# A change to a kernel

A Trainium2 kernel in Tile for eight cores. Each change is traced through the code before it is run; then its result is given, and at the end why.

## The inputs

From the reference program:

~~~python
D_MODEL = 1024
BATCH = 1
SEQ = 512
DEPTH = 2
GRID_W = 64
ROPE_THETA = 10000.0
ATTN_HEADS = 8
ATTN_KV_HEADS = 2
ATTN_HEAD_DIM = 64
ATTN_WIDTH = ATTN_HEADS * ATTN_HEAD_DIM
KV_WIDTH = ATTN_KV_HEADS * ATTN_HEAD_DIM
Q_BLOCK = 128
CONV_CH = D_MODEL - ATTN_WIDTH
CONV_WIDTH = 31
CONV_PAD = CONV_WIDTH // 2
L0_IN = ATTN_WIDTH + 2 * KV_WIDTH + 2 * CONV_CH
RET_HEADS = 4
RET_KEY_DIM = D_MODEL // RET_HEADS
RET_VAL_DIM = 2 * RET_KEY_DIM
RET_QK_WIDTH = RET_HEADS * RET_KEY_DIM
RET_V_WIDTH = RET_HEADS * RET_VAL_DIM
L1_IN = 2 * RET_QK_WIDTH + 2 * RET_V_WIDTH
RET_CHUNK = 128
FFN_HIDDEN = -(-8 * D_MODEL // (3 * 256)) * 256
DEEPNORM_ALPHA = (2 * DEPTH) ** 0.25
DEEPNORM_BETA = (8 * DEPTH) ** -0.25
LN_EPS = 1e-5
RMS_EPS = 1e-6
kernel_name = 'hybrid_attn_conv_retention_encoder'
~~~

The reference program's inputs, by name, type and shape, before any split over the cores:

~~~text
x: bfloat16 [1, 512, 1024]
l0_w_in: bfloat16 [1024, 1792]
l0_q_norm_g: bfloat16 [64]
l0_k_norm_g: bfloat16 [64]
l0_dw_w: bfloat16 [31, 512]
l0_dw_b: bfloat16 [512]
l0_conv_norm_g: bfloat16 [512]
l0_conv_norm_b: bfloat16 [512]
l0_w_out: bfloat16 [1024, 1024]
l0_ln_mix_g: bfloat16 [1024]
l0_ln_mix_b: bfloat16 [1024]
l0_ffn_w_gate: bfloat16 [1024, 2816]
l0_ffn_w_up: bfloat16 [1024, 2816]
l0_ffn_w_down: bfloat16 [2816, 1024]
l0_ln_ffn_g: bfloat16 [1024]
l0_ln_ffn_b: bfloat16 [1024]
l1_w_in: bfloat16 [1024, 6144]
l1_log_decay_fwd: bfloat16 [4]
l1_log_decay_bwd: bfloat16 [4]
l1_ret_norm_g: bfloat16 [2048]
l1_w_out: bfloat16 [2048, 1024]
l1_ln_mix_g: bfloat16 [1024]
l1_ln_mix_b: bfloat16 [1024]
l1_ffn_w_gate: bfloat16 [1024, 2816]
l1_ffn_w_up: bfloat16 [1024, 2816]
l1_ffn_w_down: bfloat16 [2816, 1024]
l1_ln_ffn_g: bfloat16 [1024]
l1_ln_ffn_b: bfloat16 [1024]
~~~

## The kernel

This version passes the check below.

~~~python
import numpy as np
import ml_dtypes
from concourse import bass, mybir
F32 = mybir.dt.float32
BF = mybir.dt.bfloat16
I32 = mybir.dt.int32
ACT = mybir.ActivationFunctionType
OP = mybir.AluOpType
AX = mybir.AxisListType
A8 = ("core_a", "core_b", "hbm")
G8 = [list(range(8))]
P = 128
ALPHA = 4.0 ** 0.25
LN_EPS = 1e-5
RMS_EPS = 1e-6
def input_shard_spec():
    col = (None, A8)
    row = (A8, None)
    return {
        "l0_ffn_w_gate": col, "l0_ffn_w_up": col, "l0_ffn_w_down": row,
        "l1_ffn_w_gate": col, "l1_ffn_w_up": col, "l1_ffn_w_down": row,
        "l0_dw_w": col, "l0_dw_b": (A8,),
        "l1_ret_norm_g": (A8,),
        "l1_log_decay_fwd": (("core_a", "core_b"),),
        "l1_log_decay_bwd": (("core_a", "core_b"),),
    }
def _angles(head_dim):
    t = np.arange(512)
    axis_dim = head_dim // 2
    inv = 10000.0 ** (-np.arange(0, axis_dim, 2, dtype=np.float64) / axis_dim)
    ang = np.concatenate([(t // 64)[:, None] * inv, (t % 64)[:, None] * inv], axis=-1)
    return ang.T
def kernel(tc, ins, outs):
    nc = tc.nc
    E = mybir.EngineType
    bf = lambda a: np.ascontiguousarray(a).astype(ml_dtypes.bfloat16)
    ang0 = _angles(64).T.reshape(4, 128, 32).transpose(1, 0, 2)
    tab0 = np.stack([np.cos(ang0), np.sin(ang0)], axis=2).astype(np.float32)
    ang1 = _angles(256)
    rope1 = np.stack([np.cos(ang1), np.sin(ang1)], axis=1)
    cmask = np.zeros((128, 64))
    cmask[np.arange(128), np.arange(128) % 64] = 0.5
    cst_d = nc.inline_tensor(bf(np.concatenate([np.eye(128), cmask], axis=1)), name="kconst_bf")
    tab0_d = nc.inline_tensor(np.ascontiguousarray(tab0), name="kconst_r0")
    rope1_d = nc.inline_tensor(bf(rope1), name="kconst_r1")
    x = ins["x"]
    w_in0 = ins["l0_w_in"]
    w_in1 = ins["l1_w_in"]
    kp = "(k p) f -> p k f"
    one = lambda v: v.rearrange("(o f) -> o f", o=1)
    import contextlib
    with contextlib.ExitStack() as st:
        sp = st.enter_context(tc.sbuf_pool(name="acts", bufs=1))
        tp = st.enter_context(tc.sbuf_pool(name="tmp", bufs=2))
        ps = st.enter_context(tc.psum_pool(name="ps", bufs=5))
        ph = st.enter_context(tc.psum_pool(name="ph", bufs=1))
        pss = st.enter_context(tc.psum_pool(name="pss", bufs=2))
        V = nc.vector
        S = nc.scalar
        G = nc.gpsimd
        mixA = sp.tile([64, 8, 64], BF, name="mixA")
        mixC = sp.tile([P, 8, 32], BF, name="mixC")
        ag1 = [sp.tile([P, 8, 8, w], BF, name=f"ag1_{i}") for i, w in enumerate((16, 16, 32))]
        ag2 = [sp.tile([P, 8, 8, w], BF, name=f"ag2_{i}") for i, w in enumerate((16, 16, 32))]
        ag3 = [sp.tile([P, 8, 8, w], BF, name=f"ag3_{i}") for i, w in enumerate((16, 16, 32))]
        rs0 = [sp.tile([P, 8, 256], BF, name=f"rs0_{h}") for h in range(2)]
        rs1 = [sp.tile([P, 8, n], BF, name=f"rs1_{i}") for i, n in enumerate((256, 128, 128))]
        gR = [sp.tile([P, 8, 2, 32], BF, name=f"gR_{h}") for h in range(2)]
        yR = [sp.tile([P, 8, 2, 32], BF, name=f"yR_{h}") for h in range(2)]
        fin = [sp.tile([n, 8, 256], BF, name=f"fin_{i}") for i, n in enumerate((128, 64, 64))]
        xh = [[sp.tile([P, 8, 16], BF, name=f"xh{l}_{i}") for i in range(2)] for l in range(3)]
        q0, q1 = slice(0, 16), slice(16, 32)
        shared = [mixA, mixC, *ag1, *ag2, *ag3, *rs0, *rs1, *gR, *yR, *fin]
        sched = st.enter_context(tc.manual_schedule(engines={E.PE, E.Activation, E.DVE, E.Pool, E.SP}))
        cc = st.enter_context(tc.collective(replica_groups=G8, shared_outs=[b[:] for b in shared], sems=len(shared)))
        semof = {id(b): s for b, s in zip(shared, cc.sems)}
        def send(dst, src_ap, pat, gather):
            kw = {"repeat": pat} if gather else {"rearrange": pat}
            s = semof[id(dst)]
            inc = cc.remote_dma_broadcast_einops(dst[:], src_ap, remote_sem=s, **kw)
            cc.wait_inc(s, inc, acquire=[dst[:]])
        last = [None]
        def mm(out, lhsT, rhs, start, stop):
            last[0] = nc.tensor.matmul(out, lhsT, rhs, start=start, stop=stop)
        def tr(out, in_, idn, **kw):
            last[0] = nc.tensor.transpose(out, in_, idn, **kw)
        DEP = mybir.DependencyInfo(mybir.DependencyClass.Sync, mybir.DependencyReason.DATA)
        bulk = []
        def pump(n=1):
            for _ in range(min(n, len(bulk))):
                d = bulk.pop(0)()
                if last[0] is not None:
                    tc.add_manual_dep(d.ins, last[0].ins.name, DEP, reason="bulk pacing")
        l0cm = tc.sbuf_pool(name="l0", bufs=1)
        l0 = l0cm.__enter__()
        cst = sp.tile([P, 192], BF, name="cst")
        ident = cst[:, 0:128]
        cmaskt = cst[:, 128:192]
        xs = l0.tile([P, 4, 1024], BF, name="xs")
        xo = l0.tile([64, 1024], BF, name="xo")
        wqkv = l0.tile([P, 8, 192], BF, name="wqkv")
        wag = l0.tile([P, 8, 128], BF, name="wag")
        tab0s = l0.tile([P, 4, 2, 32], F32, name="tab0s")
        r1 = sp.tile([P, 2, 512], BF, name="r1")
        vrE = l0.tile([17, 128], BF, name="vrE")
        vrL = sp.tile([82, 128], BF, name="vrL")
        gr = l0.tile([1, 128], BF, name="gr")
        lg = sp.tile([1, 2], BF, name="lg")
        wo0 = l0.tile([P, 8, 1024], BF, name="wo0")
        wz = sp.tile([P, 512], BF, name="wz")
        V.memset(wz[:], 0.0)
        V.memset(vrE[:], 0.0)
        V.memset(vrL[:], 0.0)
        for t in range(4):
            nc.sync.dma_start(out=xs[:, t, :], in_=x[0, t * 128:(t + 1) * 128, :])
        S.dma_start(out=cst[:], in_=cst_d[:, :])
        S.dma_start(out=lg[0:1, 0:1], in_=one(ins["l1_log_decay_fwd"][:]))
        S.dma_start(out=lg[0:1, 1:2], in_=one(ins["l1_log_decay_bwd"][:]))
        pid = nc.sync.partition_id()
        q_ = nc.sync
        q_.dma_start(out=wag[:, :, 0:64], in_=w_in0[:, bass.ds(pid * 64 + 768, 64)].rearrange(kp, p=P))
        q_.dma_start(out=wag[:, :, 64:128], in_=w_in0[:, bass.ds(pid * 64 + 1280, 64)].rearrange(kp, p=P))
        q_.dma_start(out=wqkv[:, :, 0:64], in_=w_in0[:, bass.ds(pid * 64, 64)].rearrange(kp, p=P))
        q_.dma_start(out=wqkv[:, :, 64:128], in_=w_in0[:, bass.ds((pid // 4) * 64 + 512, 64)].rearrange(kp, p=P))
        q_.dma_start(out=wqkv[:, :, 128:192], in_=w_in0[:, bass.ds((pid // 4) * 64 + 640, 64)].rearrange(kp, p=P))
        q_.dma_start(out=tab0s[:], in_=tab0_d[:, :, :, :])
        q_.dma_start(out=xo[0:32, :], in_=x[0, bass.ds(pid * 32, 32), :])
        q_.dma_start(out=xo[32:64, :], in_=x[0, bass.ds(pid * 32 + 256, 32), :])
        wo = ins["l0_w_out"]
        def load_wo0(a, b):
            for u in range(a, b):
                j, b_ = u // 2, 1 - u % 2
                q_.dma_start(out=wo0[b_ * 64:b_ * 64 + 64, 2 * j:2 * j + 2, :],
                             in_=wo[b_ * 512 + j * 128:b_ * 512 + (j + 1) * 128, :].rearrange("(r p) d -> p r d", p=64))
        load_wo0(0, 6)
        for i, n in enumerate(("l0_ln_mix_g", "l0_ln_mix_b", "l0_ln_ffn_g", "l0_ln_ffn_b",
                               "l1_ln_mix_g", "l1_ln_mix_b", "l1_ln_ffn_g", "l1_ln_ffn_b")):
            q_.dma_start(out=vrL[8 * i:8 * i + 8, :], in_=ins[n].rearrange("(a b) -> a b", b=128))
        for a in (0, 64):
            q_.dma_start(out=vrL[64:72, a:a + 64], in_=ins["l0_conv_norm_g"].rearrange("(a b) -> a b", b=64))
            q_.dma_start(out=vrL[72:80, a:a + 64], in_=ins["l0_conv_norm_b"].rearrange("(a b) -> a b", b=64))
        q_.dma_start(out=vrL[80:82, :], in_=ins["l1_ret_norm_g"].rearrange("(a b) -> a b", b=128))
        load_wo0(6, 8)
        ones = sp.tile([P, 256], BF, name="ones")
        conesd = ones[:, 0:128]
        conesv = ones[:, 128:256]
        crow = sp.tile([1, 3, 128], BF, name="crow")
        V.memset(crow[:, 0, :], 1.0)
        V.memset(crow[:, 1, :], 0.375)
        V.memset(crow[:, 2, :], 3.0)
        V.memset(ones[:, 0:128], 1.0 / 1024)
        V.memset(ones[:, 128:256], 1.0 / 512)
        cones2 = l0.tile([P, 128], BF, name="cones2")
        V.memset(cones2[:], 0.0)
        for a in (0, 64):
            V.memset(cones2[a:a + 64, a:a + 64], 1.0 / 512)
        zz = l0.tile([P, 544], BF, name="zz")
        V.memset(zz[:], 0.0)
        G.dma_start(out=gr[:, 0:64], in_=one(ins["l0_q_norm_g"][:]))
        G.dma_start(out=gr[:, 64:128], in_=one(ins["l0_k_norm_g"][:]))
        G.dma_start(out=vrE[0:15, :], in_=ins["l0_dw_w"][0:30, :].rearrange("(i s) c -> i (s c)", s=2))
        G.dma_start(out=vrE[15:16, 0:64], in_=ins["l0_dw_w"][30:31, :])
        for a in (0, 64):
            G.dma_start(out=vrE[16:17, a:a + 64], in_=one(ins["l0_dw_b"][:]))
        def B(out, in_):
            bulk.append(lambda: q_.dma_start(out=out, in_=in_))
        MW = (128, 128, 96)
        def plan_ffn(l):
            wg = sp.tile([P, 8, 352], BF, name="wg", tag="wg")
            wu = sp.tile([P, 8, 352], BF, name="wu", tag="wu")
            wd = sp.tile([P, 3, 1024], BF, name="wd", tag="wd")
            for k in (0, 4):
                for t, n in ((wg, "gate"), (wu, "up")):
                    B(t[:, k:k + 4, :], ins[f"l{l}_ffn_w_{n}"][k * 128:(k + 4) * 128, :].rearrange(kp, p=P))
            d = ins[f"l{l}_ffn_w_down"]
            B(wd[:, 0, :], d[0:128, :])
            B(wd[:, 1, :], d[128:256, :])
            B(wd[0:96, 2, :], d[256:352, :])
            return wg, wu, wd
        def newton(v, n, p0=0, p1=P, fill=()):
            fill = list(fill)
            f = lambda: fill.pop(0)() if fill else None
            mk = lambda nm: tp.tile([P, n], F32, name=nm, tag=f"{nm}{n}")[p0:p1]
            y, e, p, o = mk("nwy"), mk("nwe"), mk("nwp"), mk("nwo")
            V.tensor_scalar(out=y.bitcast(I32), in0=v.bitcast(I32), scalar1=-0.5, scalar2=float(0x5F3759DF),
                            op0=OP.mult, op1=OP.add)
            f()
            V.tensor_tensor(out=e, in0=y, in1=y, op=OP.mult)
            f()
            V.tensor_tensor(out=e, in0=e, in1=v, op=OP.mult)
            f()
            V.scalar_tensor_tensor(out=p, in0=e, scalar=-10.0 / 3.0, in1=e, op0=OP.add, op1=OP.mult)
            f()
            V.scalar_tensor_tensor(out=o, in0=p, scalar=5.0, in1=y, op0=OP.add, op1=OP.mult)
            while fill:
                f()
            return o
        vt = sp.tile([P, 82], F32, name="vt")
        vE = sp.tile([P, 17], F32, name="vE")
        def gc(i, n=32):
            return vt[:, i:i + 8].unsqueeze(2).to_broadcast([P, 8, n])
        vbox = []
        def prep_late():
            pv = pss.tile([P, 82], BF, name="pv", tag="st")
            tr(pv[:], vrL[:], ident[0:82, 0:82])
            vbox.append(pv[:])
        def vt_scale():
            gv = vt[:, 0:64].rearrange("p (l b c) -> p l b c", b=2, c=8)[:, :, 0, :]
            G.tensor_scalar(out=gv, in0=gv, scalar1=0.375, scalar2=None, op0=OP.mult)
            G.tensor_scalar(out=vt[:, 80:82], in0=vt[:, 80:82], scalar1=0.375, scalar2=None, op0=OP.mult)
        def warm(n, pool=pss, tag="st"):
            jk = pool.tile([P, 512], F32, name="jk", tag=tag)
            for _ in range(n):
                nc.tensor.matmul(jk[:], wz[:, 0:128], wz[:], start=True, stop=True)
        tw = l0.tile([1, 2], F32, name="tw")
        S.activation(out=tw[:], in_=crow[:, 0, 0:2], func=ACT.Exp)
        grb = l0.tile([P, 2, 2, 32], F32, name="grb")
        grn = l0.tile([P, 2, 32], F32, name="grn")
        Ct = l0.tile([P, 4, 2, 2, 32], F32, name="Ct")
        Sn = l0.tile([P, 4, 2, 2, 32], F32, name="Sn")
        diag = l0.tile([P, 16, 64], BF, name="diag")
        lgb = l0.tile([P, 2], F32, name="lgb")
        Dt = sp.tile([P, 896], BF, name="Dt")
        dl = l0.tile([P, 896], F32, name="dl")
        dn = l0.tile([P, 896], F32, name="dn")
        idA = sp.tile([P, 2, 128], BF, name="idA")
        xT = l0.tile([P, 8, 512], BF, name="xT")
        def x_tile(t, cp):
            pt = ps.tile([P, 8, 128], BF, name="pt", tag="mm")
            for k in range(8):
                tr(pt[:, k, :], xs[:, t, k * 128:(k + 1) * 128], ident)
            cp(xT[:, :, t * 128:(t + 1) * 128], pt[:])
        G.iota(dl[:], [[1, 896]], base=-384, channel_multiplier=-1, allow_small_or_imprecise_dtypes=True)
        warm(6)
        x_tile(0, V.tensor_copy)
        a_hi = float(np.float32(ALPHA).astype(ml_dtypes.bfloat16))
        V.tensor_scalar(out=idA[:, 0, :], in0=ident, scalar1=a_hi, scalar2=None, op0=OP.mult)
        V.tensor_scalar(out=idA[:, 1, :], in0=ident, scalar1=ALPHA - a_hi, scalar2=None, op0=OP.mult)
        x_tile(1, S.copy)
        pl = pss.tile([P, 2], F32, name="pl", tag="st")
        mm(pl[:], crow[:, 0, :], lg[:], True, True)
        warm(2)
        x_tile(2, V.tensor_copy)
        S.copy(lgb[:], pl[:])
        x_tile(3, V.tensor_copy)
        V.tensor_scalar(out=dn[:], in0=dl[:], scalar1=0.0, scalar2=lgb[:, 1:2], op0=OP.min, op1=OP.mult)
        V.tensor_scalar(out=dl[:], in0=dl[:], scalar1=0.0, scalar2=lgb[:, 0:1], op0=OP.max, op1=OP.mult)
        V.tensor_tensor(out=dl[:], in0=dl[:], in1=dn[:], op=OP.subtract)
        pgr = pss.tile([P, 128], F32, name="pgr", tag="st")
        mm(pgr[:, 0:64], crow[:, 1, :], gr[:, 0:64], True, True)
        mm(pgr[:, 64:128], crow[:, 2, :], gr[:, 64:128], True, True)
        S.copy(grb[:].rearrange("p g h d -> p (g h d)"), pgr[:])
        S.mul(grn[:], pgr[:].rearrange("p (g h d) -> p g h d", g=2, h=2)[:, :, 1, :], -1.0)
        pE = pss.tile([P, 17], BF, name="pE", tag="st")
        tr(pE[:], vrE[:], ident[0:17, 0:17])
        S.copy(vE[:], pE[:])
        G.tensor_tensor(out=diag[:], in0=cmaskt.unsqueeze(1).to_broadcast([P, 16, 64]),
                        in1=vE[:, 0:16].unsqueeze(2).to_broadcast([P, 16, 64]), op=OP.mult)
        tb = lambda i: tab0s[:, :, i, :].unsqueeze(2).to_broadcast([P, 4, 2, 32])
        gb = lambda ap: ap.unsqueeze(1).to_broadcast([P, 4, 2, 32])
        G.tensor_tensor(out=Sn[:, :, :, 0, :], in0=tb(1), in1=gb(grn[:]), op=OP.mult)
        G.tensor_tensor(out=Sn[:, :, :, 1, :], in0=tb(1), in1=gb(grb[:, :, 0, :]), op=OP.mult)
        G.tensor_tensor(out=Ct[:, :, :, 0, :], in0=tb(0), in1=gb(grb[:, :, 0, :]), op=OP.mult)
        G.tensor_tensor(out=Ct[:, :, :, 1, :], in0=tb(0), in1=gb(grb[:, :, 1, :]), op=OP.mult)
        pag = ps.tile([P, 512], F32, name="pag", tag="mm")
        for k in range(8):
            mm(pag[:], wag[:, k, :], xT[:, k, :], k == 0, k == 7)
        th = l0.tile([64, 512], F32, name="th")
        S.activation(out=th[:], in_=pag[64:128], func=ACT.Tanh, scale=0.5)
        S.activation(out=Dt[:], in_=dl[:], func=ACT.Exp)
        V.scalar_tensor_tensor(out=zz[0:64, 15:527], in0=th[:], scalar=1.0, in1=pag[0:64], op0=OP.add, op1=OP.mult)
        V.tensor_copy(zz[64:128, 14:526], zz[0:64, 15:527])
        qkT = l0.tile([64, 2, 512], BF, name="qkT")
        v0 = l0.tile([P, 4, 64], BF, name="v0")
        pq = []
        for h in range(2):
            pq_ = ps.tile([P, 2, 192], F32, name="pq", tag="mm")
            pq.append(pq_)
            for t in range(2):
                for k in range(8):
                    mm(pq_[:, t, :], xT[:, k, (2 * h + t) * 128:(2 * h + t + 1) * 128], wqkv[:, k, :], k == 0, k == 7)
        pcv = ps.tile([P, 256], F32, name="pcv", tag="mm")
        def conv(a, b):
            for u in range(a, b):
                i, h = divmod(u, 2)
                last[0] = nc.tensor.matmul(pcv[64 * h:64 * h + 64, :], diag[:, i, :], zz[:, 2 * i + 256 * h:2 * i + 256 * h + 256],
                                           start=i == 0, stop=i == 15, tile_position=(0, 64 * h))
        qkb = []
        v_ = l0.tile([P, 8], F32, name="v_")
        sqs = [l0.tile([P, 2, 128], F32, name=f"sqs{h}") for h in range(2)]
        pqs = [l0.tile([P, 2, 192], F32, name=f"pqs{h}") for h in range(2)]
        for h in range(2):
            S.copy(pqs[h][:], pq[h][:])
            S.activation(out=sqs[h][:], in_=pqs[h][:, :, 0:128], func=ACT.Square)
        rbox = [{}, {}]
        def rope_ops(h):
            pv4 = pqs[h][:, :, 0:128].rearrange("p t (g a d) -> p t g a d", g=2, a=2)
            t1 = l0.tile([P, 2, 2, 2, 32], F32, name="t1", tag="t1", bufs=2)
            t2 = l0.tile([P, 2, 2, 2, 32], F32, name="t2", tag="t2", bufs=2)
            f3 = lambda ap: ap.rearrange("p t g a d -> p t (g a d)")
            rbox[h]["t1"] = t1
            def prod():
                V.tensor_tensor(out=f3(t1[:]), in0=pqs[h][:, :, 0:128], in1=f3(Ct[:, 2 * h:2 * h + 2]), op=OP.mult)
            def half(a):
                return lambda: (V if h == 0 else G).tensor_tensor(out=t2[:, :, :, a, :], in0=pv4[:, :, :, 1 - a, :],
                                               in1=Sn[:, 2 * h:2 * h + 2, :, a, :], op=OP.mult)
            def summed():
                V.tensor_tensor(out=f3(t1[:]), in0=f3(t1[:]), in1=f3(t2[:]), op=OP.add)
            return [half(0), half(1), prod, summed]
        def sq_sum(h):
            V.tensor_reduce(out=v_[:, 4 * h:4 * h + 4], in_=sqs[h][:].rearrange("p t (g d) -> p (t g) d", g=2), axis=AX.X, op=OP.add)
        def rope_fin(fill):
            V.tensor_scalar(out=v_[:], in0=v_[:], scalar1=64 * RMS_EPS, scalar2=None, op0=OP.add)
            rq = newton(v_[:], 8, fill=fill)
            for h in range(2):
                t1 = rbox[h]["t1"]
                qb = l0.tile([P, 2, 2, 64], BF, name=f"qkb{h}")
                V.tensor_tensor(out=qb[:].rearrange("p t g d -> p (t g) d"), in0=t1[:].rearrange("p t g a d -> p (t g) (a d)"),
                                in1=rq[:, 4 * h:4 * h + 4].unsqueeze(2).to_broadcast([P, 4, 64]), op=OP.mult)
                qkb.append(qb)
        def qk_transpose(h, cp):
            pqt = ps.tile([64, 2, 256], BF, name="pqt", tag="mm")
            for g in range(2):
                for t in range(2):
                    tr(pqt[:, g, t * 128:(t + 1) * 128], qkb[h][:, t, g, :], ident)
            cp(qkT[:, :, h * 256:(h + 1) * 256], pqt[:])
        mixCs = l0.tile([P, 8, 32], BF, name="mixCs")
        pr = [l0.tile([P, 512], BF, name=f"pr{t}") for t in range(4)]
        pT = l0.tile([P, 4, 512], BF, name="pT")
        nm = l0.tile([P, 4], F32, name="nm")
        sm = l0.tile([P, 4], F32, name="sm")
        mixAs = l0.tile([64, 8, 64], BF, name="mixAs")
        psc = [None] * 4
        ptr = [None] * 4
        def score(t):
            psc[t] = ps.tile([P, 512], F32, name="psc", tag="mm")
            mm(psc[t][:], qkT[:, 0, t * 128:(t + 1) * 128], qkT[:, 1, :], True, True)
        def rowmax(t):
            V.tensor_reduce(out=nm[:, t:t + 1], in_=psc[t][:], axis=AX.X, op=OP.max, negate=True)
        def expo(t):
            S.activation(out=pr[t][:], in_=psc[t][:], func=ACT.Exp, bias=nm[:, t:t + 1], accum_out=sm[:, t:t + 1])
        def p_trans(t):
            ptr[t] = ps.tile([P, 4, 128], BF, name="ptr", tag="mm")
            for kt in range(4):
                tr(ptr[t][:, kt, :], pr[t][:, kt * 128:(kt + 1) * 128], ident)
        def p_copy(t, cp):
            cp(pT[:, :, t * 128:(t + 1) * 128], ptr[t][:])
        def pv_half(h, cp):
            ppv = ps.tile([64, 256], F32, name="ppv", tag="mm")
            for kt in range(4):
                mm(ppv[:], v0[:, kt, :], pT[:, kt, h * 256:(h + 1) * 256], kt == 0, kt == 3)
            cp(mixAs[:, :, h * 32:(h + 1) * 32], ppv[:].rearrange("p (s t) -> p s t", s=8))
        sqm = l0.tile([P, 8, 32], BF, name="sqm")
        zn = l0.tile([P, 8, 32], F32, name="zn")
        cz = l0.tile([P, 8, 64], BF, name="cz")
        cmu = l0.tile([P, 32], F32, name="cmu")
        cvv = l0.tile([P, 32], F32, name="cvv")
        cbox = {}
        bc64 = lambda ap: ap.unsqueeze(1).to_broadcast([P, 8, 32])
        cg = gc
        def conv_stat(i):
            for r in range(8):
                mm(cbox["p"][:, i, :], cones2[:], (mixC, sqm)[i][:, r, :], r == 0, r == 7)
        def conv_center():
            S.copy(cmu[:], cbox["p"][:, 0, :])
            S.copy(cvv[:], cbox["p"][:, 1, :])
            G.tensor_tensor(out=zn[:], in0=mixC[:], in1=bc64(cmu[:]), op=OP.subtract)
        wf0 = plan_ffn(0)
        B(r1[:], rope1_d[:, :, :])
        xoT = l0.tile([P, 8, 64], BF, name="xoT")
        def own_x():
            pxo = ps.tile([P, 8, 64], BF, name="pxo", tag="mm")
            for k in range(8):
                tr(pxo[:, k, :], xo[:, k * 128:(k + 1) * 128], ident[0:64, 0:64])
            S.copy(xoT[:], pxo[:])
        ro0, ro1 = rope_ops(0), rope_ops(1)
        ro0[0]()
        ro0[1]()
        sq_sum(0)
        ro0[2]()
        ro0[3]()
        ro1[0]()
        ro1[1]()
        ro1[2]()
        sq_sum(1)
        for h in range(2):
            G.tensor_copy(v0[:, 2 * h:2 * h + 2, :], pqs[h][:, :, 128:192])
        rope_fin([ro1[3]])
        conv(0, 8)
        own_x()
        conv(8, 16)
        conv(16, 32)
        S.activation(out=mixCs[:], in_=pcv[:].rearrange("p (s t) -> p s t", s=8), func=ACT.Identity, bias=vE[:, 16:17])
        send(mixC, mixCs[:], "R p S f -> S p R f", False)
        G.tensor_tensor(out=sqm[:], in0=mixC[:], in1=mixC[:], op=OP.mult)
        warm(3)
        qk_transpose(0, S.copy)
        qk_transpose(1, V.tensor_copy)
        warm(2)
        for t in range(4):
            score(t)
        for t in range(3):
            rowmax(t)
        cbox["p"] = pss.tile([P, 2, 32], F32, name="pcs", tag="st")
        conv_stat(0)
        conv_stat(1)
        prep_late()
        pump(3)
        expo(0)
        V.reciprocal(out=sm[:, 0:1], in_=sm[:, 0:1])
        rowmax(3)
        expo(1)
        expo(2)
        conv_center()
        expo(3)
        S.copy(vt[:], vbox[0])
        G.tensor_scalar(out=vt[:, 64:72], in0=vt[:, 64:72], scalar1=0.375, scalar2=None, op0=OP.mult)
        G.tensor_tensor(out=zn[:], in0=zn[:], in1=cg(64), op=OP.mult)
        vt_scale()
        warm(6, ps, "mm")
        m2 = l0.tile([P, 32], F32, name="cm2")
        def recip(t):
            V.reciprocal(out=sm[:, t:t + 1], in_=sm[:, t:t + 1])
        def scale_row(t):
            V.tensor_scalar(out=pr[t][:], in0=pr[t][:], scalar1=sm[:, t:t + 1], scalar2=None, op0=OP.mult)
        recip(1)
        scale_row(0)
        p_trans(0)
        p_copy(0, S.copy)
        S.activation(out=tw[:], in_=crow[:, 0, 0:2], func=ACT.Silu)
        scale_row(1)
        p_trans(1)
        recip(2)
        V.tensor_tensor(out=m2[:], in0=cmu[:], in1=cmu[:], op=OP.mult)
        scale_row(2)
        warm(1, ps, "mm")
        p_trans(2)
        recip(3)
        p_copy(1, V.tensor_copy)
        scale_row(3)
        V.scalar_tensor_tensor(out=cvv[:], in0=cvv[:], scalar=LN_EPS, in1=m2[:], op0=OP.add, op1=OP.subtract)
        warm(1, ps, "mm")
        p_trans(3)
        pv_half(0, S.copy)
        rsc = newton(cvv[:], 32, 0, P, [lambda: p_copy(2, V.tensor_copy), lambda: p_copy(3, V.tensor_copy)])
        pv_half(1, S.copy)
        send(mixA, mixAs[:], "R p S f -> S p R f", False)
        V.tensor_tensor(out=zn[:], in0=zn[:], in1=bc64(rsc), op=OP.mult)
        V.tensor_tensor(out=zn[:], in0=zn[:], in1=cg(72), op=OP.add)
        poh = [ph.tile([P, 8, 32], F32, name="poA", tag="hold"), ps.tile([P, 8, 32], F32, name="poB", tag="mm")]
        for h in range(2):
            for i in range(2):
                mm(poh[h][:], idA[:, i, :], xoT[:, :, 32 * h:32 * h + 32], i == 0, False)
        for h in range(2):
            S.activation(out=cz[64:128, :, 32 * h:32 * h + 32], in_=zn[64 * h:64 * h + 64], func=ACT.Silu)
        pump(99)
        warm(3)
        for h in range(2):
            V.tensor_copy(cz[0:64, :, 32 * h:32 * h + 32], mixA[:, :, 32 * h:32 * h + 32])
        def out0(h, d0, d1):
            for d in range(d0, d1):
                for r in range(8):
                    mm(poh[h][:, d, :], wo0[:, r, d * 128:(d + 1) * 128], cz[:, r, 32 * h:32 * h + 32], False, d == 7 and r == 7)
        out0(0, 0, 8)
        hl = [None, None]
        def ln_steps(h, yps, gi, bi, emit, late=False, w=32, xout=None, final=False, hook=(), pieces=None):
            box = {}
            bc = lambda ap: ap.unsqueeze(1).to_broadcast([P, 8, w])
            def s0():
                yb = tp.tile([P, 8, w], BF, name="yb", tag=f"yb{w}")
                ysq = tp.tile([P, 8, w], BF, name="ysq", tag=f"ysq{w}")
                S.copy(yb[:], yps())
                S.activation(out=ysq[:], in_=yps(), func=ACT.Square)
                box["b"] = (yb, ysq)
            def s1():
                pst = pss.tile([P, 2, w], F32, name="pst", tag="st")
                m2 = tp.tile([P, w], F32, name="m2", tag=f"m2{w}")
                vv = tp.tile([P, w], F32, name="vv", tag=f"vv{w}")
                mu = tp.tile([P, w], F32, name="mu", tag=f"mu{w}")
                d = tp.tile([P, 8, w], F32, name="d", tag=f"d{w}")
                def stat(i):
                    for c in range(8):
                        mm(pst[:, i, :], conesd, box["b"][i][:, c, :], c == 0, c == 7)
                stat(0)
                stat(1)
                V.tensor_copy(mu[:], pst[:, 0, :])
                V.tensor_tensor(out=m2[:], in0=mu[:], in1=mu[:], op=OP.mult)
                for f in hook[0:1]:
                    f()
                V.scalar_tensor_tensor(out=vv[:], in0=pst[:, 1, :], scalar=LN_EPS, in1=m2[:], op0=OP.add, op1=OP.subtract)
                for f in hook[1:]:
                    f()
                def sub():
                    V.tensor_tensor(out=d[:], in0=yps(), in1=bc(mu[:]), op=OP.subtract)
                    G.tensor_tensor(out=d[:], in0=d[:], in1=gc(gi, w), op=OP.mult)
                box["n"] = d, newton(vv[:], w, fill=[sub])
            def scaled():
                d, rs = box["n"]
                box["t"] = tp.tile([P, 8, w], F32, name="lt", tag=f"lt{w}")
                V.tensor_tensor(out=box["t"][:], in0=d[:], in1=bc(rs), op=OP.mult)
            def shifted():
                if final:
                    xb = tp.tile([P, w, 8], BF, name="xf", tag=f"xf{w}")
                    xv = xb[:].rearrange("p t c -> p c t")
                else:
                    xb = tp.tile([P, 8, w], BF, name="xb", tag="xb", bufs=4) if xout is None else xout
                    xv = xb[:]
                V.tensor_tensor(out=xv, in0=box["t"][:], in1=gc(bi, w), op=OP.add)
                box["x"] = xb
                if not late:
                    emit(h, xb)
                if xout is None and not final:
                    hl[h] = [(0, xb)]
            def s1b():
                if pieces is None:
                    scaled()
                    shifted()
                    return
                d, rs = box["n"]
                t = tp.tile([P, 8, w], F32, name="lt", tag=f"lt{w}")
                for i, xb in enumerate(pieces):
                    a = slice(16 * i, 16 * i + 16)
                    V.tensor_tensor(out=t[:, :, a], in0=d[:, :, a], in1=rs[:, a].unsqueeze(1).to_broadcast([P, 8, 16]), op=OP.mult)
                    V.tensor_tensor(out=xb[:], in0=t[:, :, a], in1=gc(bi, 16), op=OP.add)
                    emit(i, xb)
                hl[h] = [(0, pieces[0]), (16, pieces[1])]
            s1b.parts = [scaled, shifted]
            return [s0, s1, s1b, lambda: emit(h, box["x"])]
        def gather(agb):
            return lambda h, xb: send(agb[h], xb[:], "R p c t -> S p R c t", True)
        def interleave(main, side, at):
            at = dict(zip(at, side)) if side else {}
            for i, m in enumerate(main):
                if i in at:
                    at.pop(i)()
                m()
            for i in sorted(at):
                at[i]()
        def mix_norm(ypsA, ypsB, gi, agt, l):
            def piece(i):
                def emit(h, xb):
                    send(agt[i], xb[:], "R p c t -> S p R c t", True)
                return emit
            qs = [ln_steps(0, (lambda a=a: ypsA()[:, :, a:a + 16]), gi, gi + 8, piece(i), False, 16, xh[l][i])
                  for i, a in enumerate((0, 16))]
            hl[0] = [(0, xh[l][0]), (16, xh[l][1])]
            return qs[0], qs[1], ln_steps(1, ypsB, gi, gi + 8, piece(2))
        lnA, lnA2, lnB = mix_norm(lambda: poh[0][:], lambda: poh[1][:], 0, ag1, 0)
        lnA[0](); lnA2[0]()
        out0(1, 0, 3)
        lnA[1](); lnA[2]()
        out0(1, 3, 8)
        l0cm.__exit__(None, None, None)
        l1 = st.enter_context(tc.sbuf_pool(name="l1", bufs=1))
        w1a = l1.tile([P, 8, 512], BF, name="w1a")
        w1b = l1.tile([P, 8, 512], BF, name="w1b")
        hq = (pid // 2) * 256
        for t, o, c in ((w1b, 0, pid * 256 + 2048), (w1a, 256, hq + 1024), (w1a, 0, hq), (w1b, 256, pid * 256 + 4096)):
            for k in (0, 4):
                B(t[:, k:k + 4, o:o + 256], w_in1[k * 128:(k + 4) * 128, bass.ds(c, 256)].rearrange(kp, p=P))
        lnA2[1](); lnA2[2]()
        warm(7, ps, "mm")
        def ffn_gate(wf, m, box, xa, n):
            mw = MW[m]
            pg = ps.tile([P, 256], F32, name="pg", tag="mm")
            for k in range(8):
                mm(pg[0:mw, 0:n], wf[0][:, k, m * 128:m * 128 + mw], xa(k), k == 0, k == 7)
            sg = tp.tile([P, 256], F32, name="sg", tag="sg")
            S.activation(out=sg[0:mw, 0:n], in_=pg[0:mw, 0:n], func=ACT.Silu)
            box["sg"] = sg
        def ffn_up(wf, hT, m, box, xa, o, n):
            mw = MW[m]
            pu = ps.tile([P, 256], F32, name="pu", tag="mm")
            for k in range(8):
                mm(pu[0:mw, 0:n], wf[1][:, k, m * 128:m * 128 + mw], xa(k), k == 0, k == 7)
            V.tensor_tensor(out=hT[0:mw, m, o:o + n], in0=box["sg"][0:mw, 0:n], in1=pu[0:mw, 0:n], op=OP.mult)
        DG = ((0, 1, 2), (3, 4), (5, 6), (7,))
        def ffn_down_step(wf, hT, part, j, both, n, np_):
            wd = wf[2]
            pds = [ps.tile([P, 256], F32, name="pd", tag="mm") for _ in DG[j]]
            def contract(ms):
                for pd, d in zip(pds, DG[j]):
                    for m in ms:
                        mm(pd[:, 0:n], wd[0:MW[m], m, d * 128:(d + 1) * 128], hT[0:MW[m], m, 0:n], m == 0, m == 2)
            if j == 0:
                contract((0, 1))
                contract((2,))
            else:
                contract((0, 1, 2))
            for pd, d in zip(pds, DG[j]):
                cp = V.tensor_copy if both and d % 2 == 0 else S.copy
                cp(part[:, :, d, :].rearrange("p s (q t) -> p q s t", q=np_), pd[:, 0:n].rearrange("p (q s t) -> p q s t", q=np_, s=8))
        def ffn_half(pieces, wf, rsbuf, both, loads=None):
            hT = tp.tile([P, 3, 256], BF, name="hT", tag="hT")
            w = pieces[0][1].stop - pieces[0][1].start
            n, np_ = 8 * w, len(pieces)
            part = tp.tile([P, 8, 8, w * np_], BF, name="part", tag=f"part{w * np_}")
            box = {}
            steps = []
            for i, (xt, tk) in enumerate(pieces):
                xa = lambda k, xt=xt, tk=tk: xt[:, :, k, tk]
                for m in range(3):
                    steps += [lambda m=m, xa=xa: ffn_gate(wf, m, box, xa, n),
                              lambda m=m, xa=xa, i=i: ffn_up(wf, hT, m, box, xa, i * n, n)]
            steps += [lambda j=j: ffn_down_step(wf, hT, part, j, both, n * np_, np_) for j in range(3)]
            def fin_step():
                ffn_down_step(wf, hT, part, 3, both, n * np_, np_)
                send(rsbuf, part[:].rearrange("p s d t -> p s (d t)"), "R p S f -> S p R f", False)
            def paced(f, n):
                def go():
                    f()
                    pump(n)
                return go
            steps.append(fin_step)
            return [paced(f, c) for f, c in zip(steps, loads or (0,) * len(steps))]
        def ffn_ln(h, rsbuf, gi, bi, emit, late=False, tk=slice(0, 32), final=False, hook=(), split=None):
            box = {}
            w = tk.stop - tk.start
            def sm_():
                yp = (ph.tile([P, 8, w], F32, name="yp", tag="hold") if w == 32
                      else ps.tile([P, 8, w], F32, name="ypq", tag="mm"))
                o = yp[:].rearrange("p c t -> p (c t)")
                if len(hl[h]) == 1:
                    for i in range(2):
                        mm(yp[:], idA[:, i, :], hl[h][0][1][:, :, tk], i == 0, False)
                    for r in range(8):
                        mm(o, ident, rsbuf[:, r, :], False, r == 7)
                else:
                    for r in range(8):
                        mm(o, ident, rsbuf[:, r, :], r == 0, False)
                    for b, t in hl[h]:
                        for i in range(2):
                            mm(yp[:, :, b:b + 16], idA[:, i, :], t[:], False, b > 0 and i == 1)
                box["y"] = yp
                s[0]()
            s = ln_steps(h, lambda: box["y"][:], gi, bi, emit, late, w, None, final, hook, split)
            return [sm_, s[1], s[2]] + ([s[3]] if late else [])
        mA = ffn_half([(ag1[0], slice(0, 16)), (ag1[1], slice(0, 16))], wf0, rs0[0], True,
                      (1, 1, 1, 1, 0, 0, 0, 0, 1, 1, 1, 0, 0, 0, 0, 0))
        mB = ffn_half([(ag1[2], slice(0, 32))], wf0, rs0[1], False, (1, 1, 1, 1, 0, 0, 0, 0, 0, 0))
        wo1 = [l1.tile([P, 8, 1024], BF, name="wo1a"),
               l1.tile([P, 8, 1024], BF, name="wo1b")]
        wout1 = ins["l1_w_out"]
        for i in range(2):
            for k in range(8):
                B(wo1[i][:, k, :], wout1[i * 1024 + k * 128:i * 1024 + (k + 1) * 128, :])
        interleave(mA, lnB, (1, 4, 6))
        interleave(mB, ffn_ln(0, rs0[0], 16, 24, gather(ag2), split=xh[2]), (3, 4, 6))
        q1T = l1.tile([P, 2, 512], BF, name="q1T")
        k1T = l1.tile([P, 2, 512], BF, name="k1T")
        v1 = l1.tile([P, 4, 256], BF, name="v1")
        gs = [l1.tile([P, 8, 2, 32], BF, name=f"gs{h}") for h in range(2)]
        ys = [l1.tile([P, 8, 2, 32], BF, name=f"ys{h}") for h in range(2)]
        def proj_steps(h):
            hs = slice(h * 256, (h + 1) * 256)
            def pj(w, off, i, p_, n=0):
                o = p_[:, i, :].rearrange("p (s t) -> p s t", s=8)
                for a, x in ((0, ag2[0]), (16, ag2[1])) if h == 0 else ((0, ag2[2]),):
                    for k in range(8):
                        mm(o[:, :, a:a + 16] if h == 0 else p_[:, i, :], w[:, k, off + i * 128:off + (i + 1) * 128], x[:, :, k, :],
                           k == 0, k == 7)
                pump(n)
            def pj2(w, off, mid=None, n=(1, 1)):
                p_ = ps.tile([P, 2, 256], F32, name="pj", tag="mm")
                pj(w, off, 0, p_, n[0])
                if mid is not None:
                    mid()
                pj(w, off, 1, p_, n[1])
                return p_
            def rope(pq, dst):
                a = l1.tile([P, 2, 256], F32, name="ra", tag="ra", bufs=2)
                b = l1.tile([P, 2, 256], F32, name="rb", tag="rb", bufs=2)
                cb = r1[:, 0, hs].unsqueeze(1).to_broadcast([P, 2, 256])
                sb = r1[:, 1, hs].unsqueeze(1).to_broadcast([P, 2, 256])
                V.tensor_tensor(out=a[:], in0=pq[:], in1=cb, op=OP.mult)
                V.tensor_tensor(out=b[:], in0=pq[:], in1=sb, op=OP.mult)
                V.tensor_tensor(out=dst[:, 0, hs], in0=a[:, 0, :], in1=b[:, 1, :], op=OP.subtract)
                V.tensor_tensor(out=dst[:, 1, hs], in0=a[:, 1, :], in1=b[:, 0, :], op=OP.add)
            def gate(pg, mid=None):
                sg = l1.tile([P, 2, 256], F32, name="sgg", tag="sgg", bufs=1)
                S.activation(out=sg[:], in_=pg[:], func=ACT.Silu)
                if mid is not None:
                    mid()
                for i in range(2):
                    S.mul(gs[h][:, :, i, :], sg[:, i, :].rearrange("p (s t) -> p s t", s=8), vt[:, 80 + i:81 + i])
                send(gR[h], gs[h][:], "R p S i t -> S p R i t", False)
            def v_copy(pv_):
                vT = l1.tile([P, 2, 256], BF, name="vT", tag="vT", bufs=2)
                S.copy(vT[:], pv_[:])
                return vT
            def v_trans(vT):
                pvt = ps.tile([P, 2, 256], BF, name="pvt", tag="mm")
                for t in range(2):
                    for i in range(2):
                        tr(pvt[:, t, i * 128:(i + 1) * 128], vT[:, i, t * 128:(t + 1) * 128], ident)
                S.copy(v1[:, 2 * h:2 * h + 2, :], pvt[:])
            return pj, pj2, rope, gate, v_copy, v_trans
        l2 = ffn_ln(1, rs0[1], 16, 24, lambda h, xb: gather(ag2)(2, xb))
        pj, pj2, rope, gate, v_copy, v_trans = proj_steps(0)
        wf1 = plan_ffn(1)
        pk_ = pj2(w1a, 256, None, (2, 1))
        rope(pk_, k1T)
        l2[0]()
        pv_ = pj2(w1b, 0, l2[1])
        vT = v_copy(pv_)
        pq_ = pj2(w1a, 0, lambda: v_trans(vT), (1, 0))
        l2[2]()
        rope(pq_, q1T)
        pg_ = pj2(w1b, 256, None, (1, 1))
        gate(pg_)
        pj, pj2, rope, gate, v_copy, v_trans = proj_steps(1)
        sTs = [l1.tile([P, 4, 256], BF, name=f"sT{h}") for h in range(2)]
        def ret_s(h, kk):
            pk = ps.tile([P, 2, 256], F32, name="pk", tag="mm")
            for j in range(2):
                kt = 2 * kk + j
                for i in range(2):
                    mm(pk[:, j, :], k1T[:, i, kt * 128:(kt + 1) * 128], q1T[:, i, h * 256:(h + 1) * 256], i == 0, i == 1)
            for j in range(2):
                kt = 2 * kk + j
                o = 384 - 128 * kt + 256 * h
                V.scalar_tensor_tensor(out=sTs[h][:, kt, :], in0=pk[:, j, :], scalar=1.0 / 16.0, in1=Dt[:, o:o + 256],
                                       op0=OP.mult, op1=OP.mult)
        def ret_y(h):
            sT = sTs[h]
            for i in range(2):
                py = ps.tile([P, 256], F32, name="py", tag="mm")
                for kt in range(4):
                    mm(py[:], v1[:, kt, i * 128:(i + 1) * 128], sT[:, kt, :], kt == 0, kt == 3)
                S.copy(ys[h][:, :, i, :], py[:].rearrange("p (s t) -> p s t", s=8))
            send(yR[h], ys[h][:], "R p S i t -> S p R i t", False)
        f4 = lambda ap, n=4: ap.rearrange("p (h r) i t -> p h (r i) t", h=n)
        b4 = lambda ap: ap.unsqueeze(2).to_broadcast([P, 4, 4, 32])
        def gn_square(h):
            ysq = l1.tile([P, 8, 2, 32], BF, name="ysqr", tag="ysqr", bufs=2)
            S.activation(out=ysq[:], in_=yR[h][:], func=ACT.Square)
            return ysq
        def gn_stats(h, ysq):
            pm = pss.tile([P, 2, 4, 32], F32, name="pm", tag="st")
            for w, t in enumerate((yR[h], ysq)):
                g = t.rearrange("p (a r) i t -> p r i a t", r=2)
                for c in range(4):
                    mm(pm[:, w], conesv, g[:, c // 2, c % 2], c == 0, c == 3)
            return pm
        def gn_start(h, pm):
            yn = l1.tile([P, 8, 2, 32], F32, name="yn", tag="yn", bufs=2)
            mean = pm[:, 0].rearrange("p a t -> p (a t)")
            m2 = tp.tile([P, 128], F32, name="m2", tag="m2g")
            vv = tp.tile([P, 128], F32, name="vv", tag="vvg")
            S.activation(out=m2[:], in_=mean, func=ACT.Square)
            V.tensor_tensor(out=f4(yn[:]), in0=f4(yR[h][:]), in1=b4(pm[:, 0]), op=OP.subtract)
            G.tensor_tensor(out=yn[:], in0=yn[:], in1=gR[h][:], op=OP.mult)
            V.scalar_tensor_tensor(out=vv[:], in0=pm[:, 1].rearrange("p a t -> p (a t)"), scalar=LN_EPS, in1=m2[:],
                                   op0=OP.add, op1=OP.subtract)
            rr = newton(vv[:], 128)
            return yn, b4(rr.rearrange("p (a t) -> p a t", a=4))
        def gn_end(h, yn, rb):
            ynb = [l1.tile([P, 4, 2, 32], BF, name=f"ynb{a}", tag=f"ynb{a}", bufs=2) for a in range(2)]
            for a in range(2):
                V.tensor_tensor(out=f4(ynb[a][:], 2), in0=f4(yn[:, 4 * a:4 * a + 4], 2), in1=rb[:, 2 * a:2 * a + 2], op=OP.mult)
            return ynb
        def out1_res(h):
            po1 = ph.tile([P, 8, 32], F32, name="po1", tag="hold") if h == 0 else ps.tile([P, 8, 32], F32, name="po1b", tag="mm")
            for b, t in hl[h]:
                for i in range(2):
                    mm(po1[:, :, b:b + 16] if h == 0 else po1[:], idA[:, i, :], t[:], i == 0 and b == 0, False)
            return po1
        def out1(po1, ynb, mid=None):
            def contract(d, a):
                for c in range(8):
                    mm(po1[:, d, :], wo1[a][:, c, d * 128:(d + 1) * 128], ynb[a][:, c // 2, c % 2, :], False,
                       d == 7 and a == 1 and c == 7)
            contract(0, 0)
            contract(1, 0)
            contract(0, 1)
            if mid is not None:
                mid()
            contract(1, 1)
            for d in range(2, 8):
                contract(d, 0)
                contract(d, 1)
        pk_ = pj2(w1a, 256, None, (2, 1))
        rope(pk_, k1T)
        ret_s(0, 0)
        pv_ = pj2(w1b, 0, None, (2, 1))
        vT = v_copy(pv_)
        ret_s(0, 1)
        pq_ = pj2(w1a, 0, lambda: v_trans(vT), (1, 0))
        rope(pq_, q1T)
        ret_y(0)
        pg_ = ps.tile([P, 2, 256], F32, name="pgB", tag="mm")
        pj(w1b, 256, 0, pg_)
        pump(2)
        ret_s(1, 0)
        ret_s(1, 1)
        gnA = gn_stats(0, gn_square(0))
        nA = gn_start(0, gnA)
        ret_y(1)
        pj(w1b, 256, 1, pg_)
        gb = {}
        gate(pg_, lambda: gb.update(q=gn_square(1)))
        nA = gn_end(0, *nA)
        poA = out1_res(0)
        pB = {"y": out1_res(1)}
        warm(3)
        def mid_out():
            gb["s"] = gn_stats(1, gb["q"])
            pump(99)
        out1(poA, nA, mid_out)
        nB = gn_end(1, *gn_start(1, gb["s"]))
        l3, l3c, l3b = mix_norm(lambda: poA[:], lambda: pB["y"][:], 32, ag3, 1)
        l3[0](); l3c[0](); l3[1](); l3[2](); l3c[1](); l3c[2]()
        out1(pB["y"], nB)
        def out_fn(i, base, w):
            m = 4 * w
            def go(h, xf):
                rows = xf[:].rearrange("p t (j a) -> p a (t j)", a=2)
                pf = ps.tile([P, 2, 128], BF, name="pf", tag="mm")
                for a in range(2):
                    tr(pf[0:m, a, :], rows[:, a, :], ident)
                fo = tp.tile([P, 256], BF, name="fo", tag="fo")
                (S.copy if i == 1 else V.tensor_copy)(fo[0:m, :], pf[0:m].rearrange("p a b -> p (a b)"))
                send(fin[i], fo[0:m, :], "R p f -> S p R f", True)
                dst = outs[0][0, 256 * h:256 * h + 256, :].rearrange("(r t) d -> r t d", t=32)[:, base:base + w, :]
                dst = dst.rearrange("r t (j f) -> (t j) r f", j=4)
                for b, e, eng in (((0, 32, nc.sync), (32, 64, nc.scalar)) if i == 2 else ((0, m, nc.sync),)):
                    eng.dma_start(out=dst[b:e], in_=fin[i][b:e])
            return go
        mA = ffn_half([(ag3[0], slice(0, 16)), (ag3[1], slice(0, 16))], wf1, rs1[0], True)
        mB = ffn_half([(ag3[2], q0)], wf1, rs1[1], False) + ffn_half([(ag3[2], q1)], wf1, rs1[2], True)
        lA = ffn_ln(0, rs1[0], 48, 56, out_fn(0, 0, 32), True, final=True)
        l0_ = ffn_ln(1, rs1[1], 48, 56, out_fn(1, 0, 16), True, q0, True)
        l1_ = ffn_ln(1, rs1[2], 48, 56, out_fn(2, 16, 16), False, q1, True, l0_[2].parts)
        interleave(mA, l3b, (1, 4, 6))
        interleave(mB, lA[:3], (5, 7, 9))
        l0_[0]()
        lA[3]()
        warm(2)
        l0_[1]()
        l1_[0]()
        l1_[1]()
        l0_[3]()
        l1_[2]()
~~~

## The check

Each version is built for the chip and then run in the instruction-level simulator with its race detector on. The run must end, and the outputs must be finite and agree with the reference within bounds. A version can fail by a data race, a semaphore race, a deadlock, NaN or inf, wrong values, a read of memory that it has not written, or a refusal by the build. The simulator fills memory that was never written with NaN and refuses most reads of bytes that still belong to an earlier tile. Tile gives a tile its slot at its first write; tiles of one tag take their slots in the order in which the code first writes them, while other ready work may be reordered; a deadlock over slots is found when the kernel is built. The race detector takes semaphore waits and drains, with what follows from them, as order. Queue order serves between TensorE's matmuls and transposes, except in the row-tile case below; on another engine it does not order a compute instruction's write after an earlier compute instruction's read, whatever the distance. It also counts as data races, when nothing orders them, two engines on one PSUM bank and 32-partition quadrant, reads included; two matmuls from different row tiles of one tiling mode into one bank and quadrant; and two Pool instructions in which different Q7 cores both read or both write the same 16 partitions, the cores being counted from each operand's start partition. A wait on an engine's compute instruction covers its earlier compute instructions. Most reads of SBUF or PSUM bytes last written under another tensor's name are refused, padding included.

## Change 1, to the kernel above

~~~diff
--- before.py
+++ after.py
@@ -197,6 +197,8 @@
             return o
         vt = sp.tile([P, 82], F32, name="vt")
         vE = sp.tile([P, 17], F32, name="vE")
+        def table(f):
+            S.activation(out=tw[:], in_=crow[:, 0, 0:2], func=f)
         def gc(i, n=32):
             return vt[:, i:i + 8].unsqueeze(2).to_broadcast([P, 8, n])
         vbox = []
@@ -427,7 +429,7 @@
         scale_row(0)
         p_trans(0)
         p_copy(0, S.copy)
-        S.activation(out=tw[:], in_=crow[:, 0, 0:2], func=ACT.Silu)
+        table(ACT.Silu)
         scale_row(1)
         p_trans(1)
         recip(2)
@@ -453,6 +455,7 @@
                 mm(poh[h][:], idA[:, i, :], xoT[:, :, 32 * h:32 * h + 32], i == 0, False)
         for h in range(2):
             S.activation(out=cz[64:128, :, 32 * h:32 * h + 32], in_=zn[64 * h:64 * h + 64], func=ACT.Silu)
+        table(ACT.Sqrt)
         pump(99)
         warm(3)
         for h in range(2):
@@ -463,7 +466,7 @@
                     mm(poh[h][:, d, :], wo0[:, r, d * 128:(d + 1) * 128], cz[:, r, 32 * h:32 * h + 32], False, d == 7 and r == 7)
         out0(0, 0, 8)
         hl = [None, None]
-        def ln_steps(h, yps, gi, bi, emit, late=False, w=32, xout=None, final=False, hook=(), pieces=None):
+        def ln_steps(h, yps, gi, bi, emit, late=False, w=32, xout=None, final=False, hook=(), pieces=None, root=False):
             box = {}
             bc = lambda ap: ap.unsqueeze(1).to_broadcast([P, 8, w])
             def s0():
@@ -483,6 +486,21 @@
                         mm(pst[:, i, :], conesd, box["b"][i][:, c, :], c == 0, c == 7)
                 stat(0)
                 stat(1)
+                if root:
+                    sd = tp.tile([P, w], F32, name="sd", tag=f"sd{w}")
+                    S.activation(out=m2[:], in_=pst[:, 0, :], func=ACT.Square)
+                    V.tensor_copy(mu[:], pst[:, 0, :])
+                    for f in hook[0:1]:
+                        f()
+                    V.tensor_tensor(out=d[:], in0=yps(), in1=bc(mu[:]), op=OP.subtract)
+                    V.scalar_tensor_tensor(out=vv[:], in0=pst[:, 1, :], scalar=LN_EPS, in1=m2[:], op0=OP.add, op1=OP.subtract)
+                    G.tensor_tensor(out=d[:], in0=d[:], in1=gc(gi, w), op=OP.mult)
+                    S.activation(out=sd[:], in_=vv[:], func=ACT.Sqrt, scale=0.140625)
+                    for f in hook[1:]:
+                        f()
+                    V.reciprocal(out=sd[:], in_=sd[:])
+                    box["n"] = d, sd[:]
+                    return
                 V.tensor_copy(mu[:], pst[:, 0, :])
                 V.tensor_tensor(out=m2[:], in0=mu[:], in1=mu[:], op=OP.mult)
                 for f in hook[0:1]:
@@ -541,14 +559,16 @@
                 def emit(h, xb):
                     send(agt[i], xb[:], "R p c t -> S p R c t", True)
                 return emit
-            qs = [ln_steps(0, (lambda a=a: ypsA()[:, :, a:a + 16]), gi, gi + 8, piece(i), False, 16, xh[l][i])
+            qs = [ln_steps(0, (lambda a=a: ypsA()[:, :, a:a + 16]), gi, gi + 8, piece(i), False, 16, xh[l][i], root=i == 0 or l == 1)
                   for i, a in enumerate((0, 16))]
             hl[0] = [(0, xh[l][0]), (16, xh[l][1])]
             return qs[0], qs[1], ln_steps(1, ypsB, gi, gi + 8, piece(2))
         lnA, lnA2, lnB = mix_norm(lambda: poh[0][:], lambda: poh[1][:], 0, ag1, 0)
         lnA[0](); lnA2[0]()
         out0(1, 0, 3)
-        lnA[1](); lnA[2]()
+        lnA[1]()
+        table(ACT.Silu)
+        lnA[2]()
         out0(1, 3, 8)
         l0cm.__exit__(None, None, None)
         l1 = st.enter_context(tc.sbuf_pool(name="l1", bufs=1))
@@ -613,7 +633,7 @@
                 return go
             steps.append(fin_step)
             return [paced(f, c) for f, c in zip(steps, loads or (0,) * len(steps))]
-        def ffn_ln(h, rsbuf, gi, bi, emit, late=False, tk=slice(0, 32), final=False, hook=(), split=None):
+        def ffn_ln(h, rsbuf, gi, bi, emit, late=False, tk=slice(0, 32), final=False, hook=(), split=None, root=False):
             box = {}
             w = tk.stop - tk.start
             def sm_():
@@ -633,7 +653,7 @@
                             mm(yp[:, :, b:b + 16], idA[:, i, :], t[:], False, b > 0 and i == 1)
                 box["y"] = yp
                 s[0]()
-            s = ln_steps(h, lambda: box["y"][:], gi, bi, emit, late, w, None, final, hook, split)
+            s = ln_steps(h, lambda: box["y"][:], gi, bi, emit, late, w, None, final, hook, split, root)
             return [sm_, s[1], s[2]] + ([s[3]] if late else [])
         mA = ffn_half([(ag1[0], slice(0, 16)), (ag1[1], slice(0, 16))], wf0, rs0[0], True,
                       (1, 1, 1, 1, 0, 0, 0, 0, 1, 1, 1, 0, 0, 0, 0, 0))
@@ -799,6 +819,7 @@
         pj(w1b, 256, 1, pg_)
         gb = {}
         gate(pg_, lambda: gb.update(q=gn_square(1)))
+        table(ACT.Sqrt)
         nA = gn_end(0, *nA)
         poA = out1_res(0)
         pB = {"y": out1_res(1)}
@@ -810,6 +831,7 @@
         nB = gn_end(1, *gn_start(1, gb["s"]))
         l3, l3c, l3b = mix_norm(lambda: poA[:], lambda: pB["y"][:], 32, ag3, 1)
         l3[0](); l3c[0](); l3[1](); l3[2](); l3c[1](); l3c[2]()
+        table(ACT.Silu)
         out1(pB["y"], nB)
         def out_fn(i, base, w):
             m = 4 * w
@@ -828,9 +850,14 @@
             return go
         mA = ffn_half([(ag3[0], slice(0, 16)), (ag3[1], slice(0, 16))], wf1, rs1[0], True)
         mB = ffn_half([(ag3[2], q0)], wf1, rs1[1], False) + ffn_half([(ag3[2], q1)], wf1, rs1[2], True)
+        up = mB[15]
+        def last_up():
+            up()
+            table(ACT.Sqrt)
+        mB[15] = last_up
         lA = ffn_ln(0, rs1[0], 48, 56, out_fn(0, 0, 32), True, final=True)
-        l0_ = ffn_ln(1, rs1[1], 48, 56, out_fn(1, 0, 16), True, q0, True)
-        l1_ = ffn_ln(1, rs1[2], 48, 56, out_fn(2, 16, 16), False, q1, True, l0_[2].parts)
+        l0_ = ffn_ln(1, rs1[1], 48, 56, out_fn(1, 0, 16), True, q0, True, root=True)
+        l1_ = ffn_ln(1, rs1[2], 48, 56, out_fn(2, 16, 16), False, q1, True, l0_[2].parts, root=True)
         interleave(mA, l3b, (1, 4, 6))
         interleave(mB, lA[:3], (5, 7, 9))
         l0_[0]()
~~~

### Trace

1. Hunks in order.
(a) New `table(f)`: an ACT activation that writes `tw[:]` and reads `crow[:, 0, 0:2]`.
(b) The old direct Silu on `tw` becomes `table(ACT.Silu)`.
(c) `table(ACT.Sqrt)` follows the two `cz` Silus.
(d) `ln_steps` gains `root`. Its branch uses a new tp tag `sd{w}`, ACT reads of `pst` and of `vv`, and a DVE reciprocal.
(e) `mix_norm` passes `root=i == 0 or l == 1`.
(f) `table(ACT.Silu)` goes between `lnA[1]()` and `lnA[2]()`.
(g) `ffn_ln` passes `root` through.
(h) `table(ACT.Sqrt)` goes after the second `gate`, `table(ACT.Silu)` after the `l3` line.
(i) `mB[15]` is wrapped with `table(ACT.Sqrt)`; `l0_` and `l1_` take `root=True`.

2. Is `tw` bound when `table` runs? The def stands before `tw = l0.tile([1, 2], F32, name="tw")`, but Python resolves the name at the call. The first call is in the softmax section, long after the binding and after the first Exp write. `crow[:, 0, :]` is in `sp` and was set by `V.memset(crow[:, 0, :], 1.0)`. The name and the source bytes are in order; Sqrt of 1.0 is finite.

3. Is the scaling of the root branch right? `newton` starts from the bit trick and ends with `p + 5` times y, where p = (e − 10/3)·e. At e = 1 the factor is −7/3 + 5 = 8/3, which the 0.375 in `vt_scale` undoes. The new branch takes `Sqrt` with `scale=0.140625`, and 0.140625 = 0.375². Its reciprocal is 1/(0.375·sqrt(v)) = (8/3)/sqrt(v). The factors agree. LN_EPS is already inside `vv`, so the Sqrt argument stays positive except for rounding.

4. PSUM in the root branch: `S.activation(out=m2[:], in_=pst[:, 0, :], func=ACT.Square)` and `V.tensor_copy(mu[:], pst[:, 0, :])` read one bank from two engines. The PSUM page of the Trainium skill counts even read against read as a collision. Tile's bank tracker orders any same-bank pair of two engines within a tensor, so the DVE copy gets a wait on ACT. The matmuls into `pst` also precede both. No operand breaks a rule: each DVE instruction has one PSUM tensor at most (`yps()` beside `bc(mu[:])` in SBUF; `pst[:, 1, :]` beside `m2`), and Pool touches only `d` and `vt` in SBUF.

5. Slots of `sd16` (tp, bufs=2). Writes in order: lnA, then l3, l3c, then l0_, l1_. lnA's `sd` is read in `lnA[2]`. In the third norm, `l3[1](); l3[2](); l3c[1](); l3c[2]()` reads each before the next pair. l0_'s `sd` is read by `scaled`, run as `hook[0:1]` in `l1_[1]`, and l1_'s own `sd` is in the other slot. `box["n"]` of l0_ is set in `l0_[1]()`, before that hook. `shifted` runs as `hook[1:]` before the reciprocal, and `box["t"]` exists by then. No cycle here. Growth is 64 bytes times two buffers.

6. `mB[15]`: each half with one piece gives 6 gate/up steps, 3 down steps and a fin step, 10 in all. Index 15 is 10 + 5, the up step for m = 2 of the second half. That is the last Silu's consumer, so the Sqrt warm-up falls after every Silu of that half. Right index. `interleave(mB, …)` reads the list after the replacement.

7. The remaining matter is where `tw` lives. It is `l0.tile`, and `l0cm.__exit__(None, None, None)` closes `l0` right after `out0(1, 3, 8)`. Which calls come after? Calls (b), (c) and (f) are before the exit. The two in (h) and the one in (i) are after it: after the second `gate`, after `l3c[2]()`, and in `last_up`. All three write `tw[:]`, a tile of a closed pool. Does any line move `tw` to `sp`? The diff touches no such line. In the earlier version the last use of `tw` was the Silu in the softmax section, inside `l0`'s life.

8. What takes that space? `l1 = st.enter_context(tc.sbuf_pool(name="l1", bufs=1))` opens directly after the exit. Counting `l0` in declaration order to `tw`: xs 8192, xo 2048, wqkv 3072, wag 2048, tab0s 1024, vrE 256, gr 256, wo0 16384, cones2 256 and zz 1088 come to 34624 bytes. In `l1`, w1a and w1b take 16384 and wo1a another 16384, so wo1b would start at 32768 and cover 34624, if the pool reuses the same base. The exact neighbour is uncertain, but the tiles of `l1` take over the `l0` region.

9. What order does Tile give? A release of a tile depends on all its accessors, so `tw`'s release includes the three late ACT writes. A tile of `l1` over these bytes may be first written only after that release. Take w1a, w1b or wo1b: its load waits for `tw`'s release, which waits for `table(ACT.Sqrt)` in `last_up`. That instruction sits on the ACT queue, scheduled manually, behind `S.activation(out=sg…, func=ACT.Silu)` of the second FFN. That in turn needs `ag3`, sent from the `l3` norms, which need `poA` from `out1(poA, nA, …)`. `out1` reads `wo1[a]`, and the projections before it read w1a and w1b. So the load waits for a write that waits for the load's consumers: a closed circle whichever of these weights lies there.

10. Other ways it could end. If the pool exit fixes the release at that line, a later write to `tw` may be refused outright by a builder check. If nothing checks it, the ACT write lands in `l1` bytes on partition 0, and a matmul over wo1b reads bytes last written under another name. The printed lines do not show the builder's handling of a use after exit. None of these readings leaves the kernel correct unless the bytes lie in an unread gap.

11. Weighing. The arithmetic, PSUM order, slots and the `mB` index all close. The fault is the use of `tw` past the exit of `l0`. With releases depending on all accessors, the first thing met is a slot cycle between `tw` and the `l1` weights, which the build finds. Refusal as a builder check ranks second, a read of another tile's bytes third. Forecast: deadlock.

Verdict before the run: it deadlocks (chance of passing: 8 in 100).

### Result

The version deadlocked.

~~~text
concourse.bass_interp.DeadlockException: Deadlock detected!
Core 0, ins I-788, BassTilePoolBoundary (release boundary of pool l0) from kernel.py::573 deadlocked waiting for instruction I-2485, InstActivation from kernel.py::201 to complete in instruction I-788
Core 0, ins I-788, BassTilePoolBoundary (release boundary of pool l0) from kernel.py::573 deadlocked waiting for instruction I-1660, InstActivation from kernel.py::201 to complete in instruction I-788
Core 0, ins I-789, BassTilePoolBoundary (alloc boundary of pool l1) from kernel.py::574 deadlocked waiting for instruction I-788, BassTilePoolBoundary (release boundary of pool l0) from kernel.py::573 to complete in instruction I-789
Core 0, ins I-859, InstDMACopy from kernel.py::166 deadlocked waiting for instruction I-789, BassTilePoolBoundary (alloc boundary of pool l1) from kernel.py::574 to complete in instruction I-859
Core 0, ins I-874, InstDMACopy from kernel.py::166 deadlocked waiting for instruction I-789, BassTilePoolBoundary (alloc boundary of pool l1) from kernel.py::574 to complete in instruction I-874
Core 0, ins I-874, InstDMACopy from kernel.py::166 deadlocked waiting for instruction I-859, InstDMACopy from kernel.py::166 to start in instruction I-874
Core 0, ins I-886, InstDMACopy from kernel.py::166 deadlocked waiting for
~~~

## Trying a fix

Steps 7 and 9 found it: `tw` lies in `l0`. The release boundary of pool l0, I-788, waits for I-2485 and I-1660, activations of line 201 in `table`; l1's alloc boundary I-789 waits for I-788, and the loads I-859 and I-874 for I-789. The message is cut after I-886.

~~~diff
--- before.py
+++ after.py
@@ -215,5 +215,5 @@
             for _ in range(n):
                 nc.tensor.matmul(jk[:], wz[:, 0:128], wz[:], start=True, stop=True)
-        tw = l0.tile([1, 2], F32, name="tw")
+        tw = sp.tile([1, 2], F32, name="tw")
         S.activation(out=tw[:], in_=crow[:, 0, 0:2], func=ACT.Exp)
         grb = l0.tile([P, 2, 2, 32], F32, name="grb")
~~~

With `tw` in `sp`, the release boundary of l0 waits for no `table` call after the exit, so l1 opens as before. `sp` grows by a padded 32 bytes per partition, while `sd16` adds 128 in `tp`; the space total is a small risk. The later calls only write `tw` on ACT in queue order. The root branch, its mu copy and the Square on one bank, and the hook order run for the first time past this point, which is the larger risk. Chance of passing: 82 in 100.

The patched version passed the check.

The run passed, so the late `table` calls no longer hold the pool boundary, and the space total and the root branch hold too; the patched version was not run on a chip. The patch cures the fault for the check and gives up nothing of the change, only a padded 32 bytes per partition in `sp`. A separate scratch tile in `sp` for the three late calls would serve as well.

## Why change 1 failed

A pool's release boundary waits for every access to the pool's tiles, those issued after its exit included, and by default the alloc boundary of a pool opened behind it on its bytes waits for that release. The message names two of the three late calls in that wait. Those calls stand on ACT behind work that needs the weights loaded into `l1`, so the release waits for work that waits for the release. Before change 1 the `l0` line was safe, because the last write of `tw` was the Silu in the softmax section, ahead of `l0cm.__exit__(None, None, None)`.

On a chip. The build stops while the instructions are being ordered, so no program exists and nothing reaches a chip.

The trace in hindsight. The forecast was right. Step 7 decided it, by sorting the calls of `table` into those before and those after the exit: three and three. Step 9 is too narrow: "whichever of these weights lies there" makes the wait depend on which tile covers the bytes of `tw`, but the message shows whole-pool boundaries. Step 10's "unless the bytes lie in an unread gap" is false for the same reason: no byte position frees the load. Step 11's "slot cycle between `tw` and the `l1` weights" is really a cycle over pool boundaries. Step 8's sums, 34624 and 32768, recount correctly but decide nothing. The result settles step 10's doubt over use after exit: here it ends in deadlock. In the patched version the question no longer arises, since `tw` outlives `l0`.

To carry over. When a change adds calls that read or write an existing scratch tile, find the pool that owns the tile and look for new calls after that pool's exit. Where a pool opened behind that exit waits for its release and feeds work that such a call depends on, or that stands ahead of it in an engine's fixed order (here by `tc.manual_schedule`), the kernel deadlocks.
